# A change to a kernel

A Trainium2 kernel in Tile. Each change is traced through the code before it is run; then its result is given, and at the end why.

## The inputs

From the reference program:

~~~python
D_MODEL = 2048
BATCH = 1
SEQ = 256
DEPTH = 2
GRID_W = 64
CTX_LEN = 256
D_POOL = D_MODEL // 2
D_ATTN = D_MODEL // 2
D_MIX = D_POOL + D_ATTN
POOL_WINDOWS = (2, 4, 8, 16)
N_POOL_GROUPS = len(POOL_WINDOWS)
POOL_GROUP = D_POOL // N_POOL_GROUPS
DIFF_HEAD_DIM = 64
N_DIFF_HEADS = D_ATTN // (2 * DIFF_HEAD_DIM)
V_HEAD_DIM = 2 * DIFF_HEAD_DIM
ROPE_PAIRS = DIFF_HEAD_DIM // 4
ROPE_BASE = 10000.0
Q_BLOCK = 128
EPS = 1e-6
O_POOL_V = 0
O_POOL_G = O_POOL_V + D_POOL
O_Q = O_POOL_G + D_POOL
O_K = O_Q + D_ATTN
O_V = O_K + D_ATTN
O_ATTN_G = O_V + D_ATTN
D_IN = O_ATTN_G + D_ATTN
DEPTH_2 = 1
N_MEM = 256
RET_HEADS = 8
RET_QK_DIM = 128
RET_V_DIM = 256
D_RET_QK = RET_HEADS * RET_QK_DIM
D_RET_V = RET_HEADS * RET_V_DIM
RET_CHUNK = 128
RNN_WIDTH = D_MODEL
RNN_BLOCKS = 16
RNN_BLOCK = RNN_WIDTH // RNN_BLOCKS
RNN_CONV = 4
RG_C = 8.0
XA_HEADS = 4
XA_HEAD_DIM = D_MODEL // XA_HEADS
D_FF = 5632
FFN_CONV = 3
NORM_EPS = 1e-6
GN_EPS = 1e-5
MAX_POS_OFFSET = 1024
def setup_inputs(seed=0):
    out = dict(first_inputs(seed))
    for name, value in second_inputs(seed + 1).items():
        if name != "x":
            out[name + "_2"] = value
    return out
def setup_inputs(seed=0):
    import zlib
    import numpy as np
    out = dict(_drawn_inputs(seed))
    spreads = {}
    factors = {'norm_w': 3.715,
     'pool_scale': 5.678,
     'q_norm_w': 8.0,
     'k_norm_w': 8.0,
     'lambda_q1': 2.942,
     'lambda_q2': 2.676,
     'lambda_k2': 3.469,
     'subln_w': 20.636,
     'norm_mix_w_2': 8.0,
     'ret_gn_w_2': 54.577,
     'rnn_conv_b_2': 51.295,
     'rg_w_a_2': 2.829,
     'rg_b_a_2': 200.0,
     'rg_b_x_2': 64.0,
     'norm_xa_w_2': 37.03,
     'norm_mem_w_2': 36.611,
     'norm_ffn_w_2': 37.057,
     'ffn_conv_b_2': 64.0,
     'final_norm_w_2': 20.086}
    for name, (base, spread) in spreads.items():
        noise = np.random.default_rng([zlib.crc32(name.encode()), seed]).standard_normal(out[name].shape)
        drawn = base * np.exp(spread * noise) if base else spread * noise
        out[name] = __import__('jax').numpy.asarray(drawn.astype(out[name].dtype))
    for name, factor in factors.items():
        out[name] = (out[name] * factor).astype(out[name].dtype)
    return out
~~~

## The kernel

This version passes the check below. Parts that the changes do not touch are left out, as marked.

~~~python
import math
from collections import deque
from contextlib import ExitStack
import numpy as np
import concourse.bass as bass
import concourse.tile as tile
from concourse import mybir
F32 = mybir.dt.float32
F32R = mybir.dt.float32r
I32 = mybir.dt.int32
AF = mybir.ActivationFunctionType
ALU = mybir.AluOpType
PSUM = bass.MemoryType.PSUM
DRAM = bass.MemoryType.DRAM
P = 128
D = 2048
KT = D // P
T = 256
EPS = 1e-6
GN_EPS = 1e-5
RG_C = 8.0
D_FF = 5632
O_POOL_V, O_POOL_G, O_Q, O_K, O_V, O_G = 0, 1024, 2048, 3072, 4096, 5120
POOL_WINDOWS = (2, 4, 8, 16)
RSQRT_MAGIC = 0x5F3759DF
ROUND_MAGIC = 12582912.0
XA_SCALE = 512 ** -0.5
def shape_constants():
    c = {}
    c["c_ident"] = np.eye(P, dtype=np.float32)
    c["c_ones"] = np.ones((P, P), np.float32)
    sel = np.zeros((P, 2), np.float32)
    for g in range(4):
# ... lines 34 to 39 left out
    row, col = (t // 64).astype(f32), (t % 64).astype(f32)
    ar, ac = row[:, None] * inv, col[:, None] * inv
    cs = np.concatenate([np.cos(ar), np.cos(ar), np.cos(ac), np.cos(ac)], 1)
    sn = np.concatenate([-np.sin(ar), np.sin(ar), -np.sin(ac), np.sin(ac)], 1)
    c["c_rope"] = np.stack([cs, sn], 0).astype(f32).reshape(2, 2, P, 64)
    edge = np.zeros((4, 2, 8), np.float32)
    for g, w in enumerate(POOL_WINDOWS):
        h = w // 2
        for i in range(h):
            edge[g, 0, i] = 1.0 / (i + h)
            edge[g, 1, i] = 1.0 / min(w, h + (h - i))
    c["c_edge"] = edge.reshape(64)
    m = np.arange(P)[:, None]
    n = np.arange(2 * P)[None, :]
    dec = np.zeros((8, P, 2 * P), np.float32)
    for h in range(8):
        gamma = 1.0 - 2.0 ** (-5.0 - h)
        dec[h] = np.where(n >= m, gamma ** np.maximum(n - m, 0).astype(np.float64) * P ** -0.5, 0.0)
    c["c_decay"] = dec
    c["c_invf"] = f32(10000.0) ** (-np.arange(0, 64, dtype=f32) * f32(2.0) / f32(P))
    return c
class Side:
    def __init__(self):
        self.q = deque()
    def add(self, gen):
        self.q.append(gen)
    def pump(self, n=1):
        while n > 0 and self.q:
            try:
                next(self.q[0])
                n -= 1
            except StopIteration:
                self.q.popleft()
    def drain(self, gen=None):
        while self.q and (gen is None or gen in self.q):
            self.pump(1)
def build(nc, tc, I, out, stop=None, probe=None):
    with ExitStack() as ctx:
        _build(ctx, nc, tc, I, out, stop, probe)
def _build(ctx, nc, tc, I, out, stop, probe):
    pe, dve, act, pool, sp = nc.tensor, nc.vector, nc.scalar, nc.gpsimd, nc.sync
    NST, NW = 6, 5
    PRI_E = 300
    cst = ctx.enter_context(tc.tile_pool(name="cst", bufs=1))
    wst = ctx.enter_context(tc.tile_pool(name="wst", bufs=NST))
    wsp = ctx.enter_context(tc.tile_pool(name="wsp", bufs=NW))
    blkp = ctx.enter_context(tc.tile_pool(name="blk", bufs=24))
    s2p = ctx.enter_context(tc.tile_pool(name="s2", bufs=11))
    smp = ctx.enter_context(tc.tile_pool(name="sm", bufs=32))
    accp = ctx.enter_context(tc.tile_pool(name="acc", bufs=4, space=PSUM))
    psp = ctx.enter_context(tc.tile_pool(name="ps", bufs=2, space=PSUM))
    tpp = ctx.enter_context(tc.tile_pool(name="tp", bufs=2, space=PSUM))
    drp = ctx.enter_context(tc.tile_pool(name="dr", bufs=1, space=DRAM))
    def blk(shape, dt=F32):
        return blkp.tile(list(shape), dt, tag="blk", name="blk")
    def s2(shape, dt=F32):
        return s2p.tile(list(shape), dt, tag="s2", name="s2")
    def sm(n):
        if n <= 8:
            return smp.tile([P, n], F32, tag="sm", name="sm")
        return smp.tile([P, n], F32, tag="sml", name="sml", bufs=6)
    def acc(shape=(P, 512)):
        return accp.tile(list(shape), F32, tag="acc", name="acc")
    def ps(shape=(P, 512)):
        return psp.tile(list(shape), F32, tag="ps", name="ps")
    def tp(shape=(P, 512)):
        return tpp.tile(list(shape), F32, tag="tp", name="tp")
    def const(shape, name, dt=F32):
        return cst.tile(list(shape), dt, tag=name, name=name)
    def dram(shape, name):
        return drp.tile(list(shape), F32, tag=name, name=name)
    def mm(o, l, r, start, stop):
        pe.matmul(o, l, r, start=start, stop=stop, skip_group_check=True)
    def tt(o, a, b, op, eng=dve):
        eng.tensor_tensor(out=o, in0=a, in1=b, op=op)
    def stt(o, a, s, b, op0, op1, eng=dve):
        eng.scalar_tensor_tensor(out=o, in0=a, scalar=s, in1=b, op0=op0, op1=op1)
    def ts(o, a, s1, op0, s2_=None, op1=None, eng=dve):
        if op1 is None:
            eng.tensor_scalar(out=o, in0=a, scalar1=s1, scalar2=None, op0=op0)
        else:
            eng.tensor_scalar(out=o, in0=a, scalar1=s1, scalar2=s2_, op0=op0, op1=op1)
    def actf(o, a, f, **kw):
        act.activation(out=o, in_=a, func=f, **kw)
    MUL, ADD, SUB = ALU.mult, ALU.add, ALU.subtract
    def flat2(t):
        names = "abcd"[:len(t.shape) - 1]
        return t.rearrange(f"p {' '.join(names)} -> p ({' '.join(names)})")
    def bc(ap, axis, n):
        u = ap.unsqueeze(axis)
        shape = list(u.shape)
        shape[axis] = n
        return u.to_broadcast(shape)
    def rstd(ss, k, inv_n, eps):
        v, y, t = sm(k), sm(k), sm(k)
        ts(v, ss, inv_n, MUL, eps, ADD)
        ts(y.bitcast(I32), v.bitcast(I32), 1, ALU.logical_shift_right)
        ts(y.bitcast(I32), y.bitcast(I32), -1, MUL, RSQRT_MAGIC, ADD)
        for _ in range(3):
            tt(t, y, y, MUL)
            stt(t, t, -0.5, v, MUL, MUL)
            stt(y, t, 1.5, y, ADD, MUL)
        return y
    units = []
    def w_loads(w, rows, cols):
        n0, res = 0, []
        for c0, n in cols:
            res.append((n0, n, w[rows[0]:rows[1], c0:c0 + n].rearrange("(k p) n -> p k n", p=P)))
            n0 += n
        return res
    def plan_w(key, w, cols, groups=range(4)):
        for u, g in enumerate(groups):
            units.append(("w", (key, u), w_loads(w, (g * 512, (g + 1) * 512), cols)))
    def plan_ada(l, i):
        c, g = divmod(i, 4)
        units.append(("a", ("ada", l, i), w_loads(I["w_ada"][l], (g * 512, (g + 1) * 512), [(c * 512, 512)])))
    class Stream:
        def __init__(self):
            self.pos = self.loaded = self.splitted = 0
            self.st, self.w = {}, {}
        def _loads(self):
            while self.loaded < 2 * len(units):
                j = self.loaded - NST
                if j >= 0 and not (j < self.pos or (units[j // 2][0] == "w" and j < self.splitted)):
                    break
                t = wst.tile([P, 2, 512], F32, tag="st", name="st")
                i, h = divmod(self.loaded, 2)
                for n0, n, src in units[i][2]:
                    sp.dma_start(t[:, :, n0:n0 + n], src[:, 2 * h:2 * h + 2])
                self.st[self.loaded] = t
                self.loaded += 1
        def prefetch(self):
            self._loads()
        def _ahead(self):
            while self.splitted < self.loaded:
                j = self.splitted
                if units[j // 2][0] == "w":
                    if len(self.w) == NW:
                        break
                    st = self.st.pop(j)
                    hi = wsp.tile([P, 2, 512], F32R, tag="hi", name="hi")
                    lo = wsp.tile([P, 2, 512], F32R, tag="lo", name="lo")
                    act.copy(hi, st)
                    tt(lo, st, hi.bitcast(F32), SUB)
                    self.w[j] = (hi, lo)
                self.splitted += 1
                self._loads()
        def half(self, key, h):
            j = self.pos
            assert j % 2 == h and units[j // 2][1] == key, (units[j // 2][1], key)
            self._loads()
            self._ahead()
            self.pos += 1
            return self.st.pop(j) if units[j // 2][0] == "a" else self.w.pop(j)
    W = Stream()
    side = Side()
    heads = Side()
    N_FIRST = 6
    L0_ada = [(0, i) for i in range(32, 48)] + [(1, i) for i in range(48)]
    def plan():
        for i in range(N_FIRST):
            plan_ada(0, i)
        for i in range(28):
            c, u = divmod(i, 4)
            g = c % 4
            nm = "xa_w_k_2" if c < 4 else "xa_w_v_2"
            units.append(("w", ((nm, g), u), w_loads(I[nm][0], (u * 512, (u + 1) * 512), [(g * 512, 512)])))
            if i + N_FIRST < 32:
                plan_ada(0, i + N_FIRST)
        for l in range(2):
            a = len(units)
            for hp in range(4):
                plan_w(("qk", l, hp), I["w_in"][l], [(O_Q + hp * 256, 256), (O_K + hp * 256, 256)])
                plan_w(("vg", l, hp), I["w_in"][l], [(O_V + hp * 256, 256), (O_G + hp * 256, 256)])
            for g in range(4):
                plan_w(("pool", l, g), I["w_in"][l], [(O_POOL_V + g * 256, 256), (O_POOL_G + g * 256, 256)])
            for c in range(4):
                plan_w(("wout", l, c), I["w_out"][l], [(c * 512, 512)], (2, 3, 0, 1))
            if l == 0:
                ws = units[a:]
                del units[a:]
                for w, (al, ai) in zip(ws, L0_ada):
                    units.append(w)
                    plan_ada(al, ai)
                plan_w(("xa_w_v_2", 3), I["xa_w_v_2"][0], [(3 * 512, 512)])
        w2 = I["w_in_2"][0]
        for p_ in range(4):
            plan_w(("rqk", p_), w2, [(p_ * 256, 256), (1024 + p_ * 256, 256)])
            plan_w(("rv", p_), w2, [(2048 + p_ * 512, 512)])
            plan_w(("rg", p_), w2, [(4096 + p_ * 512, 512)])
        for c in range(4):
            plan_w(("xr", c), w2, [(6144 + c * 512, 512)])
            plan_w(("yr", c), w2, [(8192 + c * 512, 512)])
            plan_w(("ga", c), w2, [(10240 + c * 512, 512)])
            plan_w(("pret", c), I["w_proj_ret_2"][0], [(c * 512, 512)])
        for c in range(4):
            plan_w(("gb", c), w2, [(12288 + c * 512, 512)])
            plan_w(("prnn", c), I["w_proj_rnn_2"][0], [(c * 512, 512)])
        for c in range(4):
            plan_w(("mix", c), I["w_mix_out_2"][0], [(c * 512, 512)])
        for c in range(4):
            plan_w(("xq", c), I["xa_w_q_2"][0], [(c * 512, 512)])
        for c in range(4):
            plan_w(("xo", c), I["xa_w_o_2"][0], [(c * 512, 512)])
        for h0, h1 in FFN_HALVES:
            for j in range(h0 // 2, h1 // 2):
                plan_w(("up", j), I["ffn_w_up_2"][0], [(j * 256, 256), (D_FF + j * 256, 256)])
            for c in range(4):
                plan_w(("down", h0, c), I["ffn_w_down_2"][0], [(c * 512, 512)], range(h0 // 4, h1 // 4))
    FFN_HALVES = ((0, 24), (24, 44))
    plan()
    def gemm(key, nu, outs, acts, kts, hook):
        for u in range(nu):
            first, last = u == 0, u == nu - 1
            for h in range(2):
                whi, wlo = W.half((key, u), h)
                for mode, o, tk, wc, fb in outs:
                    for j in range(2):
                        ah, al = acts(kts[4 * u + 2 * h + j])
                        ah, al = ah[:, tk], al[:, tk]
                        wh, wl = whi[:, j, wc], wlo[:, j, wc]
                        if mode == "A":
                            seq = ((ah, wh), (ah, wl), (al, wh))
                        else:
                            seq = ((wh, ah), (wh, al), (wl, ah))
                        e = h + j
                        for n, (l, r) in enumerate(seq):
                            mm(o, l, r, first and e == 0 and n == 0 and fb, last and e == 2 and n == 2)
                hook(u, h)
    sl = slice
    def outs_B(banks, tk, wcol0=0, n=None):
        res, i = [], 0
        for b in banks:
            for j in range(b.shape[1]):
                res.append(("B", b[:, j], tk, sl(wcol0 + i * P, wcol0 + (i + 1) * P), j == 0))
                i += 1
        return res
    XALL = sl(0, T)
    ident = const([P, P], "ident")
    identr = const([P, P], "identr", F32R)
    ones = const([P, P], "ones")
    selt = const([P, 2], "sel")
    edge = const([P, 64], "edge")
    sp.dma_start(ident, I["c_ident"])
    act.copy(identr, ident)
    cs = const([P, 2 * KT + 30], "cs")
    pool.memset(cs, 0.0)
    vrows = [
        ("c", I["c"].rearrange("o (k p) -> (o k) p", p=P)),
        ("c_ctx", I["c_ctx"].rearrange("(k p) -> k p", p=P)),
        ("norm_mem", I["norm_mem_w_2"].rearrange("o (k p) -> (o k) p", p=P)),
        ("gn", I["ret_gn_w_2"].rearrange("o (k p) -> (o k) p", p=P)),
        ("norm_w", I["norm_w"].rearrange("l (k p) -> (l k) p", p=P)),
        ("b_ada", I["b_ada"].rearrange("l (k p) -> (l k) p", p=P)),
        ("pool_scale", I["pool_scale"].rearrange("l (k p) -> (l k) p", p=P)),
        ("subln", I["subln_w"]),
# ... lines 296 to 310 left out
    ngr = (tot + P - 1) // P
    vcol = const([P, ngr * P], "vcol")
    def vc(nm, i, n=1):
        return vcol[:, voff[nm] + i:voff[nm] + i + n]
    def load_rows(g, vr):
        pos = 0
        for nm, ap in vrows:
            r, n = 0, ap.shape[0]
            while r < n:
                o = pos % P
                k = min(n - r, P - o)
                if pos // P == g:
                    (pool if g else (sp if nm in ("c", "c_ctx") else act)).dma_start(vr[o:o + k], ap[r:r + k])
                pos += k
                r += k
    def load_vectors():
        for g in range(ngr):
            rows = min(P, tot - g * P)
            if g:
                vr = s2([P, P])
                load_rows(g, vr)
            else:
                vr = vr0
            t = tp([P, P])
            pe.transpose(t[:, :rows], vr[:rows], ident[:rows, :rows])
            act.copy(vcol[:, g * P:g * P + rows], t[:, :rows])
            yield
    mods = [const([P, 48, 2], f"mod{l}") for l in range(2)]
    Acoef = [const([P, KT, 2], f"Ac{l}") for l in range(2)]
    ada_acc = {}
    def ada_unit(l, i):
        c, g = divmod(i, 4)
        st = [W.half(("ada", l, i), h) for h in range(2)]
        b = tp()
        for j in range(4):
            k = 2 * (4 * g + j)
            mm(b[32 * j:32 * j + 32], cs[:, k:k + 32], st[j // 2][:, j % 2], True, True)
        if g == 0:
            ada_acc[0] = s2([P, 512])
            act.copy(ada_acc[0], b)
        else:
            tt(ada_acc[0], ada_acc[0], b, ADD)
        if g == 3:
            side.add(ada_fin(l, c, ada_acc[0]))
    def ada_fin(l, c, a):
        yield
        b = tp([P, 4, 2])
        for n in range(4):
            mm(b[:, n], a[:, n * P:(n + 1) * P], selt, True, True)
        tt(mods[l][:, 4 * c:4 * c + 4], b, bc(vc("b_ada", 48 * l + 4 * c, 4), 2, 2), ADD)
        if c in (4, 5, 6, 7):
            k = 4 * (c - 4)
            stt(Acoef[l][:, k:k + 4], mods[l][:, 4 * c:4 * c + 4], 1.0,
                bc(vc("norm_w", 16 * l + k, 4), 2, 2), ADD, MUL)
    def bcast_free(r, nt, dst):
        dg = s2([P, nt, P])
        for t in range(nt):
            ts(dg[:, t], ident, r[:, t:t + 1], MUL)
        b = tp([P, nt * P])
        for t in range(nt):
            mm(b[:, t * P:(t + 1) * P], ones, dg[:, t], True, True)
        act.copy(dst, b)
    def token_sums(ssacc, nt):
        b = tp([P, nt])
        for t in range(nt):
            mm(b[:, t:t + 1], ssacc[:, t * P:(t + 1) * P], ones[:, 0:1], True, True)
        return b
    XT = dram([KT // 2, P, 2, 512], "XT")
    KTD = dram([KT // 2, P, 2, T], "KTD")
    VD = dram([2, P, D], "VD")
    MEMD = dram([KT // 2, P, 2, T], "MEMD")
    def token_loads(srcs, half):
        res = []
        for s in srcs:
            t = blk([P, 1024])
            act.dma_start(t, s[:, half * 1024:(half + 1) * 1024])
            res.append(t)
        return res
    def tok_tiles(a):
        return [a[0, t * P:(t + 1) * P] for t in range(2)]
    mem_acts = [None] * 8
    rbm = const([P, 512], "rb")
    vr0 = s2([P, P])
    load_rows(0, vr0)
    W.prefetch()
    mem_tok = [token_loads(tok_tiles(I["mem_2"]), i) for i in range(2)]
    def mem_prep():
        h = mem_tok
        ss = sm(4)
        junk = blk([P, 1024])
        for t in range(2):
            for i in range(2):
                actf(junk, h[i][t], AF.Square, accum_out=ss[:, 2 * t + i:2 * t + i + 1])
        s_ = sm(2)
        tt(s_, ss[:, 0::2], ss[:, 1::2], ADD)
        r = rstd(s_, 2, 1.0 / D, EPS)
        rb = rbm[:, 0:T]
        bcast_free(r, 2, rb)
        for k2 in range(8):
            b = tp([P, 2, T])
            for j in range(2):
                k = 2 * k2 + j
                for t in range(2):
                    pe.transpose(b[:, j, t * P:(t + 1) * P], h[k // 8][t][:, (k % 8) * P:(k % 8 + 1) * P], ident)
            u = s2([P, 2, T])
            a = blk([P, 2, 2, T], F32R)
            for j in range(2):
                stt(u[:, j], b[:, j], vc("norm_mem", 2 * k2 + j), rb, MUL, MUL)
            act.copy(a[:, :, 0], u)
            tt(a[:, :, 1], u, a[:, :, 0].bitcast(F32), SUB)
            pool.dma_start(MEMD[k2], u)
            mem_acts[k2] = a
    def pair_acts(lst):
        return lambda k: (lst[k // 2][:, k % 2, 0], lst[k // 2][:, k % 2, 1])
    xT = [None] * 8
    def x_prep():
        srcs = tok_tiles(I["ctx"]) + tok_tiles(I["x"])
        ss = sm(8)
        for half in range(2):
            h = token_loads(srcs, half)
            for t in range(4):
                junk = s2([P, 512])
                junk2 = s2([P, 512])
                s_ = sm(2)
                actf(junk, h[t][:, :512], AF.Square, accum_out=s_[:, 0:1])
                actf(junk2, h[t][:, 512:], AF.Square, accum_out=s_[:, 1:2])
                tt(ss[:, 4 * half + t:4 * half + t + 1], s_[:, 0:1], s_[:, 1:2], ADD)
                if t % 2:
                    yield
            for k2 in range(4):
                o = blk([P, 2, 512])
                for j in range(2):
                    k = 2 * k2 + j
                    b = tp()
                    for t in range(4):
                        pe.transpose(b[:, t * P:(t + 1) * P], h[t][:, k * P:(k + 1) * P], ident)
                    act.copy(o[:, j], b)
                xT[4 * half + k2] = o
                yield
        s_ = sm(4)
        tt(s_, ss[:, 0:4], ss[:, 4:8], ADD)
        r = rstd(s_, 4, 1.0 / D, EPS)
        yield
        bcast_free(r, 4, rbm)
    def startup():
        vecs = load_vectors()
        next(vecs)
        act.dma_start(ones, I["c_ones"])
        act.dma_start(selt, I["c_sel"])
        for j, nm in enumerate(("c", "c_ctx")):
            actf(cs[:, j:2 * KT:2], vc(nm, 0, KT), AF.Silu)
        for i in range(N_FIRST):
            ada_unit(0, i)
        mem_prep()
        side.add(vecs)
        side.add(x_prep())
        i = [N_FIRST]
        def hook(u, h):
            side.pump(1)
            if h:
                if i[0] < 32:
                    ada_unit(0, i[0])
                    i[0] += 1
                if i[0] == 20:
                    side.drain()
                    layer_tables(0)
        am = pair_acts(mem_acts)
        for g in range(4):
            banks = [acc((P, 2, T)) for _ in range(2)]
            gemm(("xa_w_k_2", g), 4, outs_B(banks, XALL), am, range(KT), hook)
            for t, b in enumerate(banks):
                o = s2([P, 2, T])
                act.copy(o, b)
                pool.dma_start(KTD[2 * g + t], o)
        for g in range(3):
            mem_v(g, am, hook)
    def mem_v(g, am, hook):
        banks = [acc() for _ in range(2)]
        outs = [("A", banks[t], sl(t * P, (t + 1) * P), sl(0, 512), True) for t in range(2)]
        gemm(("xa_w_v_2", g), 4, outs, am, range(KT), hook)
        for t, b in enumerate(banks):
            o = s2([P, 512])
            act.copy(o, b)
            pool.dma_start(VD[t, :, g * 512:(g + 1) * 512], o)
    def mem_reload(k2):
        u = s2([P, 2, T])
        pool.dma_start(u, MEMD[k2])
        a = blk([P, 2, 2, T], F32R)
        act.copy(a[:, :, 0], u)
        tt(a[:, :, 1], u, a[:, :, 0].bitcast(F32), SUB)
        mem_acts[k2] = a
    lamt = const([P, 2], "lam")
    CW = const([P, 2, 2, 64], "CW")
    SW = const([P, 2, 2, 64], "SW")
    WQK = const([P, 2, 64], "WQK")
    subl = const([P, 2], "subl")
    eng_edge = act
    act.dma_start(edge, I["c_edge"].partition_broadcast(P))
    def lam_init(l):
        return 0.8 - 0.6 * math.exp(-0.3 * l)
    def layer_tables(l):
        lv = s2([P, 4, 64])
        for i, nm in enumerate(("lambda_q1", "lambda_k1", "lambda_q2", "lambda_k2")):
            act.dma_start(lv[:, i], I[nm][l].partition_broadcast(P))
        act.dma_start(WQK[:, 0], I["q_norm_w"][l].partition_broadcast(P))
        act.dma_start(WQK[:, 1], I["k_norm_w"][l].partition_broadcast(P))
        rt = s2([P, 2, 2, 64])
        for i in range(2):
            act.dma_start(rt[:, i], I["c_rope"][i].rearrange("t p d -> p t d"))
        pr = s2([P, 2, 64])
        tt(pr, lv[:, 0::2], lv[:, 1::2], MUL)
        e = sm(4)
        dve.tensor_reduce(out=e[:, 0:2], in_=pr, op=ADD, axis=mybir.AxisListType.X)
        actf(e[:, 2:4], e[:, 0:2], AF.Exp)
        tt(e[:, 0:1], e[:, 3:4], e[:, 2:3], SUB)
        ts(lamt[:, l:l + 1], e[:, 0:1], -lam_init(l), ADD)
        ts(subl[:, l:l + 1], vc("subln", l), 1.0 - lam_init(l), MUL)
        for tx in range(2):
            tt(CW[:, tx], bc(rt[:, 0, tx], 1, 2), WQK, MUL)
            sv = SW[:, tx].rearrange("p q (e s i) -> p q e s i", e=2, s=2)
            wv = WQK.rearrange("p q (e s i) -> p q e s i", e=2, s=2)
# ... lines 532 to 535 left out
    def seg(j):
        return sl(0, T) if j == 1 else sl(T, 2 * T)
    def make_h(l, k, xk):
        u = s2([P, 512])
        a = blk([P, 2, 512], F32R)
        for j in (1, 0):
            s_ = seg(j)
            B = mods[l][:, k, j:j + 1]
            stt(u[:, s_], xk[:, s_], Acoef[l][:, k, j:j + 1], rbm[:, s_], MUL, MUL)
            actf(a[:, 0, s_], u[:, s_], AF.Identity, bias=B)
            stt(a[:, 1, s_], u[:, s_], B, a[:, 0, s_].bitcast(F32), ADD, SUB)
        return a
    class Layer:
        pass
    def layer(l, hT):
        full = l == 0
        M = dram([KT, P, 512], "M0") if full else dram([KT // 2, P, 2, T], "M1")
# ... lines 553 to 555 left out
        def hook(u, h):
            if full and h:
                ada_unit(*L0_ada[nada[0]])
                nada[0] += 1
            heads.pump(1)
            side.pump(1)
        tg = sl(0, 512) if full else sl(T, 512)
        KTS = list(range(KT))
        def qk_chunk(hp):
            outs, banks = [], {}
            if full:
                for t in range(4):
                    banks[t] = acc()
                    outs.append(("A", banks[t], tok[t], sl(0, 512), True))
            else:
                for t in (2, 3):
                    banks[t] = acc()
                    outs.append(("A", banks[t], tok[t], sl(0, 512), True))
                b = acc()
                for t in (0, 1):
# ... lines 576 to 578 left out
            order = (0, 1, 2, 3) if full else (2, 3, 0, 1)
            raw, ss = {}, sm(32)
            if not full:
                pool.memset(ss, 1.0)
            for t in order:
                w = 512 if full or t >= 2 else T
                g = w // 64
                raw[t] = s2p.tile([P, w], F32, tag="raw", name="raw", bufs=4)
                with tc.high_priority(offset=PRI_E):
                    act.copy(raw[t], banks[t])
                    actf(banks[t], banks[t], AF.Square)
                    dve.tensor_reduce(out=ss[:, 8 * t:8 * t + g], in_=banks[t].rearrange("p (g d) -> p g d", d=64),
                                      op=ADD, axis=mybir.AxisListType.X)
            return qk_post(hp, raw, ss, order)
        qS, kS, kL, vS, gS = {}, {}, {}, {}, {}
        def qk_post(hp, raw, ss, order):
            r = rstd(ss, 32, 1.0 / 64, EPS)
            qS[hp] = [blk([P, 2, 512], F32R) for _ in range(2)]
            kS[hp] = [blk([P, 2, 512], F32R) for _ in range(2)]
            kL[hp] = blk([P, 2, 512], F32R)
            yield
            for t in order:
# ... lines 601 to 604 left out
                a3 = a.rearrange("p (g d) -> p g d", d=64)
                tt(a3, a3, bc(r[:, 8 * t:8 * t + g], 2, 64), MUL)
                if t >= 2:
                    t2 = s2([P, 512])
                    for q in range(2):
                        h4 = [x[:, 256 * q:256 * q + 256].rearrange("p (h e s i) -> p h e s i", h=4, e=2, s=2)
                              for x in (a, t2)]
                        c4 = SW[:, t - 2, q].rearrange("p (e s i) -> p e s i", e=2, s=2)
                        for s_ in range(2):
                            tt(h4[1][:, :, :, s_], h4[0][:, :, :, 1 - s_], bc(c4[:, :, s_], 1, 4), MUL)
                    av = a.rearrange("p (q h d) -> p q h d", q=2, d=64)
                    tt(av, av, bc(CW[:, t - 2], 2, 4), MUL)
                    tt(a, a, t2, ADD)
                else:
                    av = a.rearrange("p (q h d) -> p q h d", q=nq, d=64)
                    tt(av, av, bc(WQK[:, 2 - nq:2], 2, 4), MUL)
                yield
                hn = a.rearrange("p (q h n d) -> p q h n d", q=nq, h=2, n=2)
                ak = hn[:, nq - 1]
                ks = s2([P, 2, 2, 2, 64], F32R)
                act.copy(ks, bc(ak, 3, 2))
                kl = s2([P, 2, 2, 64], F32R)
                tt(kl, ak, ks[:, :, :, 0].bitcast(F32), SUB)
                if nq == 2:
                    qs = s2([P, 2, 4, 64], F32R)
                    act.copy(qs[:, :, 0::3], hn[:, 0])
                    tt(qs[:, :, 1:3], hn[:, 0], qs[:, :, 0::3].bitcast(F32), SUB)
                yield
                for src, dst in ((qs, qS[hp]), (ks, kS[hp])) if nq == 2 else ((ks, kS[hp]),):
                    b = tp([P, 2, 2, P])
                    for i in range(4):
                        pe.transpose(b[:, i // 2, i % 2].bitcast(F32R),
                                     flat2(src)[:, i * P:(i + 1) * P], identr)
                    for hh in range(2):
                        (act.copy if dst is qS[hp] else dve.tensor_copy)(dst[hh][:, :, tok[t]], b[:, hh])
                b = tp([P, 2, P])
                for i in range(2):
                    pe.transpose(b[:, i].bitcast(F32R), flat2(kl)[:, i * P:(i + 1) * P], identr)
                act.copy(kL[hp][:, :, tok[t]], b)
                yield
        def vg_chunk(hp):
            vb = [acc((P, 2, T)) for _ in range(2)]
            outs = []
            for t in range(4):
                outs.append(("A", vb[t // 2][:, t % 2], tok[t], sl(0, T), t % 2 == 0))
            if full:
                gb = [acc((P, 1, 512)) for _ in range(2)]
            else:
                gb = [acc((P, 2, T))]
            outs += outs_B(gb, tg, T)
            gemm(("vg", l, hp), 4, outs, ha, KTS, hook)
            v = blk([P, 4, T])
            g = blk([P, 2, 512 if full else T])
            with tc.high_priority(offset=PRI_E):
                for t in range(2):
                    act.copy(v[:, 2 * t:2 * t + 2], vb[t])
                if full:
                    for i in range(2):
                        actf(g[:, i], gb[i][:, 0], AF.Silu)
                else:
                    actf(g, gb[0], AF.Silu)
            vS[hp], gS[hp] = v, g
        def merged_out(k, src):
            if full:
                pool.dma_start(M[k], src)
            else:
                pool.dma_start(M[k // 2, :, k % 2], src)
        def attn(hp):
            qts = (0, 1, 2, 3) if full else (2, 3)
            nq = len(qts)
            jobs = [(hh, i) for hh in range(2) for i in range(nq)]
            stt_ = {}
            def S(hh, i):
                qt = qts[i]
                nk = T if qt < 2 else 512
                p = []
                mx, sums = sm(2), sm(2)
                for n in range(2):
                    b = ps()
                    r_ = sl(64 * n, 64 * n + 64)
                    mm(b[:, :nk], qS[hp][hh][:, n, tok[qt]], kS[hp][hh][:, n, 0:nk], True, False)
                    mm(b[:, :nk], qS[hp][hh][r_, n, tok[qt]], kL[hp][r_, hh, 0:nk], False, True)
                    dve.tensor_reduce(out=mx[:, n:n + 1], in_=b[:, :nk], op=ALU.max, axis=mybir.AxisListType.X)
                    p.append(b)
                nb = sm(2)
                ts(nb, mx, -0.125, MUL)
                e = []
                for n in range(2):
                    x_ = s2([P, nk])
                    actf(x_, p[n][:, :nk], AF.Exp, scale=0.125, bias=nb[:, n:n + 1], accum_out=sums[:, n:n + 1])
                    e.append(x_)
                rs, c1 = sm(2), sm(1)
                dve.reciprocal(out=rs, in_=sums)
                tt(c1, rs[:, 1:2], lamt[:, l:l + 1], MUL)
                ts(e[1], e[1], c1, MUL)
                stt(e[0], e[0], rs[:, 0:1], e[1], MUL, ADD)
                stt_[hh, i] = (e[0], nk // P)
            def Tr(hh, i):
                a, nk = stt_[hh, i]
                b = tp([P, nk, P])
                for k in range(nk):
                    pe.transpose(b[:, k], a[:, k * P:(k + 1) * P], ident)
                aT = s2([P, nk, P])
                act.copy(aT, b)
                stt_[hh, i] = (aT, nk)
            o4, so = {}, {}
            def AV(hh, i):
                aT, nk = stt_.pop((hh, i))
                if i == 0:
                    o4[hh], so[hh] = s2([P, nq, P]), sm(nq)
                b = tp([P, P])
                for k in range(nk):
                    mm(b, aT[:, k], vS[hp][:, k, hh * P:(hh + 1) * P], k == 0, k == nk - 1)
                dve.tensor_copy(o4[hh][:, i], b)
                actf(b, b, AF.Square, accum_out=so[hh][:, i:i + 1])
            def fin1(hh):
                r = rstd(so[hh], nq, 1.0 / P, EPS)
                tt(o4[hh], o4[hh], bc(r, 2, P), MUL)
            def fin2(hh):
                b = tp([P, nq * P])
                for i in range(nq):
                    pe.transpose(b[:, i * P:(i + 1) * P], o4[hh][:, i], ident)
                m = s2([P, nq * P])
                stt(m, b, subl[:, l:l + 1], gS[hp][:, hh], MUL, MUL)
                merged_out(8 + 2 * hp + hh, m)
# ... lines 730 to 833 left out
        def last_hook(u, h):
            hook(u, h)
            if h and u < 3:
                heads.drain()
                side.drain()
                msplit(order[u])
# ... lines 840 to 846 left out
        def late():
            msplit(order[3])
            yield
# ... lines 850 to 857 left out
    def out_proj(l, ma, hook, lt):
# ... lines 859 to 861 left out
        for c in range(4):
            if full:
                banks = [acc((P, 1, 512)) for _ in range(4)]
            else:
                banks = [acc((P, 2, T)) for _ in range(2)]
            src = [s2([P, 2, T]) for _ in range(0 if full else 2)]
            for i, t in enumerate(src):
                pool.dma_start(t, R[0][2 * c + i])
            def hk(u, h):
                hook(u, h)
                if u == 2 and h:
                    side.drain(lt)
                if full and c == 3 and h and u < 2:
                    for k2 in range(4 * u, 4 * u + 4):
                        mem_reload(k2)
            gemm(("wout", l, c), 4, outs_B(banks, sl(0, 512) if full else XALL), lambda k: ma[k], kts, hk)
            if full:
                for i, b in enumerate(banks):
                    k = 4 * c + i
                    if i % 2 == 0:
                        xn = blk([P, 2, 512])
                        res.append(xn)
                        xo = blk([P, 2, 512])
                        pool.dma_start(xo, XT[k // 2])
                    for j in (1, 0):
                        stt(xn[:, i % 2, seg(j)], b[:, 0, seg(j)], mods[l][:, 32 + k, j:j + 1],
                            xo[:, i % 2, seg(j)], MUL, ADD)
                    square_sum(xn[:, i % 2], k == 0)
                    if i % 2:
                        pool.dma_start(R[0][k // 2], xn[:, :, T:])
            else:
                resid_evac(c, banks, src, [mods[l][:, 32 + 4 * c + i, 0:1] for i in range(4)], 1, "norm_mix", res)
        return res
    ssacc = const([P, 512], "ssacc")
    def square_sum(x, first):
        if first:
            actf(ssacc, x, AF.Square)
        else:
            q = s2([P, 512])
            actf(q, x, AF.Square)
            tt(ssacc, ssacc, q, ADD, pool)
    def resid_evac(c, banks, src, gates, dst, nw, acts):
        for i, b in enumerate(banks):
            pair = 2 * c + i
            xn = s2([P, 2, T])
            if gates is None:
                tt(xn, b, src[i], ADD)
            else:
                for j in range(2):
                    stt(xn[:, j], b[:, j], gates[2 * i + j], src[i][:, j], MUL, ADD)
            a = blk([P, 2, 2, T], F32R)
            for j in range(2):
                w = vc(nw, 2 * pair + j)
                actf(a[:, j, 0], xn[:, j], AF.Identity, scale=w)
                stt(a[:, j, 1], xn[:, j], w, a[:, j, 0].bitcast(F32), MUL, SUB)
            pool.dma_start(R[dst][pair], xn)
            square_sum(xn.rearrange("p a b -> p (a b)"), pair == 0)
            acts.append(a)
    rcol = const([P, 2], "rcol")
    def norm_gen():
        s_ = s2([P, T])
        tt(s_, ssacc[:, 0:T], ssacc[:, T:], ADD)
        yield
        r = rstd(token_sums(s_, 2), 2, 1.0 / D, EPS)
        dve.tensor_copy(rcol, r)
        yield
        bcast_free(rcol, 2, rbm[:, 0:T])
        yield
    startup()
    side.drain()
    hT = {}
    R = [dram([KT // 2, P, 2, T], f"R{i}") for i in range(4)]
    for k in range(KT):
        hT[k] = make_h(0, k, xT[k // 2][:, k % 2])
    for k in range(KT // 2):
        pool.dma_start(XT[k], xT[k])
    if stop == "h0":
        for k in range(KT):
            sp.dma_start(probe[k], hT[k].bitcast(F32))
        return
    res = layer(0, hT)
    if stop == "merged0":
        return
    if stop == "x0":
        for k in range(KT // 2):
            sp.dma_start(probe[k], res[k])
        return
    side.drain()
    def x_rstd():
        r = rstd(token_sums(ssacc, 4), 4, 1.0 / D, EPS)
        yield
        bcast_free(r, 4, rbm)
    side.add(x_rstd())
    mem_v(3, pair_acts(mem_acts), lambda u, h: side.pump(1))
    for k in range(KT):
        hT[k] = make_h(1, k, res[k // 2][:, k % 2])
    if stop == "h1":
        for k in range(KT):
            sp.dma_start(probe[k], hT[k].bitcast(F32))
        return
# ... lines 962 to 964 left out
    if stop == "x1":
        for k in range(KT // 2):
            t = s2([P, 2, T])
            pool.dma_start(t, R[1][k])
            sp.dma_start(probe[k], t)
        return
    def hook_s(u, h):
        side.pump(1)
    hact = pair_acts(hw)
    rb = rbm[:, 0:T]
    KTS = range(KT)
    def evac_rb(banks, dst):
        for i, b in enumerate(banks):
            tt(dst[:, 2 * i:2 * i + 2], b, bc(rb, 1, 2), MUL)
    def rotary_tables(dst):
        pi_ = smp.tile([P, 2], I32, tag="posi", name="posi", bufs=1)
        act.dma_start(pi_, I["positions_2"][0].rearrange("(t p) -> p t", p=P))
        pf = sm(2)
        dve.tensor_copy(pf, pi_)
        fr = s2([P, 64])
        act.dma_start(fr, I["c_invf"].partition_broadcast(P))
        ang, k, kh, m = (s2([P, 2, 64]) for _ in range(4))
        for t in range(2):
            ts(ang[:, t], fr, pf[:, t:t + 1], MUL)
        ts(k, ang, 1.0 / (2 * math.pi), MUL, ROUND_MAGIC, ADD)
        ts(k, k, ROUND_MAGIC, SUB)
        ts(kh, k, 1.0 / 4096, MUL, ROUND_MAGIC, ADD)
        ts(kh, kh, ROUND_MAGIC, SUB, 4096.0, MUL)
        tt(k, k, kh, SUB)
        rest = 2 * math.pi
        for n in range(3):
            c = math.ldexp(round(math.ldexp(rest, 9 + 12 * n)), -9 - 12 * n) if n < 2 else rest
            rest -= c
            stt(ang, kh, -c, ang, MUL, ADD)
            stt(ang, k, -c, ang, MUL, ADD)
        lim = 3.1415925
        ts(ang, ang, lim, ALU.min, -lim, ALU.max)
        sn = s2([P, 2, 64])
        actf(sn, ang, AF.Sin)
        ts(ang, ang, math.pi / 2, ADD)
        ts(m, ang, math.pi, ALU.is_gt, -2 * math.pi, MUL)
        tt(ang, ang, m, ADD)
        ts(ang, ang, lim, ALU.min, -lim, ALU.max)
        co = s2([P, 2, 64])
        actf(co, ang, AF.Sin)
# ... lines 1010 to 1024 left out
        def hk(u, h):
            side.pump(1)
            if p_ == 0 and u == 2:
                side.drain(ng)
# ... lines 1029 to 1105 left out
    def split(a, o):
        act.copy(a[:, :, 0], o)
        tt(a[:, :, 1], o, a[:, :, 0].bitcast(F32), SUB)
# ... lines 1109 to 1116 left out
    def lru_table():
        lam = vc("lam", 0, KT)
        z, d, q, a_ = (smp.tile([P, KT], F32, tag=f"lt{i}", name="lt", bufs=1) for i in range(4))
        ts(z, lam, -1.0, MUL)
        tt(a_, z, lam, ALU.max)
        actf(q, a_, AF.Exp, scale=-1.0)
# ... lines 1123 to 1135 left out
    RN = dram([KT // 2, P, 2, T], "RN")
    MT = dram([KT // 2, P, 2, T], "MT")
# ... lines 1138 to 1187 left out
        actf(a2, a2, AF.Sqrt, scale=-1.0)
# ... lines 1189 to 1221 left out
    def rnn_split(ks):
        for k in ks:
            t = s2([P, 2, T])
            pool.dma_start(t, RN[k])
            a = blk([P, 2, 2, T], F32R)
            split(a, t)
            rnn_acts.append(a)
            yield
# ... lines 1230 to 1243 left out
    if stop == "mg":
        for k in range(8):
            sp.dma_start(probe[k], mg[k].bitcast(F32))
        return
    def resid_gemm(key, acts, src, dst, nw, out_acts, after=None):
        for c in range(4):
            xin = [s2([P, 2, T]) for _ in range(2)]
            for i, t in enumerate(xin):
                pool.dma_start(t, R[src][2 * c + i])
            banks = [acc((P, 2, T)) for _ in range(2)]
            gemm((key, c), 4, outs_B(banks, XALL), acts, KTS, hook_s)
            resid_evac(c, banks, xin, None, dst, nw, out_acts)
            if after:
                after(c)
# ... lines 1258 to 1275 left out
        def hk(u, h):
            side.pump(1)
            if hd == 0 and u == 2:
                side.drain(ng)
# ... lines 1280 to 1350 left out
        def hk(u, h):
            side.pump(1)
            if j == 0 and u == 2:
                side.drain(ng)
# ... lines 1355 to 1402 left out
    s_ = sm(2)
# ... lines 1404 to 1412 left out
_INS = [
# ... lines 1414 to 1420 left out
def kernel(**inputs):
# ... lines 1422 to 1427 left out
    for name, a in given.items():
        arrays[f"in_{name}_dram"] = a
        I[name] = nc.dram_tensor(f"in_{name}_dram", a.shape, mybir.dt.from_np(a.dtype), kind="ExternalInput").ap()
    o = nc.dram_tensor("out_0_dram", (1, T, D), F32, kind="ExternalOutput").ap()
# ... lines 1432 to 1436 left out
~~~

## The check

Each version is built for the chip and then run in the instruction-level simulator with its race detector on. The run must end, and the outputs must be finite and agree with the reference within bounds. A version can fail by a data race, a semaphore race, a deadlock, NaN or inf, wrong values, a read of memory that it has not written, or a refusal by the build. The simulator fills memory that was never written with NaN and refuses most reads of bytes that still belong to an earlier tile. Tile gives a tile its slot at its first write; tiles of one tag take their slots in the order in which the code first writes them, while other ready work may be reordered; a deadlock over slots is found when the kernel is built.

## Change 1, to the kernel above

~~~diff
--- before.py
+++ after.py
@@ -194,7 +194,7 @@
     W = Stream()
     side = Side()
     heads = Side()
-    N_FIRST = 6
+    N_FIRST = 2
     L0_ada = [(0, i) for i in range(32, 48)] + [(1, i) for i in range(48)]
     def plan():
         for i in range(N_FIRST):
@@ -390,22 +390,14 @@
         return [a[0, t * P:(t + 1) * P] for t in range(2)]
     mem_acts = [None] * 8
     rbm = const([P, 512], "rb")
+    rbk = const([P, T], "rbk")
+    rmem = const([P, 2], "rmem")
     vr0 = s2([P, P])
     load_rows(0, vr0)
     W.prefetch()
     mem_tok = [token_loads(tok_tiles(I["mem_2"]), i) for i in range(2)]
     def mem_prep():
         h = mem_tok
-        ss = sm(4)
-        junk = blk([P, 1024])
-        for t in range(2):
-            for i in range(2):
-                actf(junk, h[i][t], AF.Square, accum_out=ss[:, 2 * t + i:2 * t + i + 1])
-        s_ = sm(2)
-        tt(s_, ss[:, 0::2], ss[:, 1::2], ADD)
-        r = rstd(s_, 2, 1.0 / D, EPS)
-        rb = rbm[:, 0:T]
-        bcast_free(r, 2, rb)
         for k2 in range(8):
             b = tp([P, 2, T])
             for j in range(2):
@@ -415,11 +407,22 @@
             u = s2([P, 2, T])
             a = blk([P, 2, 2, T], F32R)
             for j in range(2):
-                stt(u[:, j], b[:, j], vc("norm_mem", 2 * k2 + j), rb, MUL, MUL)
+                w = vc("norm_mem", 2 * k2 + j)
+                actf(u[:, j], b[:, j], AF.Copy, scale=w)
             act.copy(a[:, :, 0], u)
             tt(a[:, :, 1], u, a[:, :, 0].bitcast(F32), SUB)
             pool.dma_start(MEMD[k2], u)
             mem_acts[k2] = a
+        ss = sm(4)
+        junk = blk([P, 1024])
+        for t in range(2):
+            for i in range(2):
+                actf(junk, h[i][t], AF.Square, accum_out=ss[:, 2 * t + i:2 * t + i + 1])
+        s_ = sm(2)
+        tt(s_, ss[:, 0::2], ss[:, 1::2], ADD)
+        r = rstd(s_, 2, 1.0 / D, EPS)
+        dve.tensor_copy(rmem, r)
+        bcast_free(r, 2, rbk)
     def pair_acts(lst):
         return lambda k: (lst[k // 2][:, k % 2, 0], lst[k // 2][:, k % 2, 1])
     xT = [None] * 8
@@ -480,7 +483,7 @@
             gemm(("xa_w_k_2", g), 4, outs_B(banks, XALL), am, range(KT), hook)
             for t, b in enumerate(banks):
                 o = s2([P, 2, T])
-                act.copy(o, b)
+                tt(o, b, bc(rbk, 1, 2), MUL)
                 pool.dma_start(KTD[2 * g + t], o)
         for g in range(3):
             mem_v(g, am, hook)
@@ -490,7 +493,7 @@
         gemm(("xa_w_v_2", g), 4, outs, am, range(KT), hook)
         for t, b in enumerate(banks):
             o = s2([P, 512])
-            act.copy(o, b)
+            actf(o, b, AF.Copy, scale=rmem[:, t:t + 1])
             pool.dma_start(VD[t, :, g * 512:(g + 1) * 512], o)
     def mem_reload(k2):
         u = s2([P, 2, T])
@@ -633,13 +636,12 @@
                 for src, dst in ((qs, qS[hp]), (ks, kS[hp])) if nq == 2 else ((ks, kS[hp]),):
                     b = tp([P, 2, 2, P])
                     for i in range(4):
-                        pe.transpose(b[:, i // 2, i % 2].bitcast(F32R),
-                                     flat2(src)[:, i * P:(i + 1) * P], identr)
+                        mm(b[:, i // 2, i % 2], flat2(src)[:, i * P:(i + 1) * P], identr, True, True)
                     for hh in range(2):
                         (act.copy if dst is qS[hp] else dve.tensor_copy)(dst[hh][:, :, tok[t]], b[:, hh])
                 b = tp([P, 2, P])
                 for i in range(2):
-                    pe.transpose(b[:, i].bitcast(F32R), flat2(kl)[:, i * P:(i + 1) * P], identr)
+                    mm(b[:, i], flat2(kl)[:, i * P:(i + 1) * P], identr, True, True)
                 act.copy(kL[hp][:, :, tok[t]], b)
                 yield
         def vg_chunk(hp):
~~~

### Trace

1. The hunks in order.
 - `N_FIRST` 6 → 2: the unit plan, the up-front `ada_unit` calls, the start of `i` in `hook`.
 - New consts `rbk` [P,256] and `rmem` [P,2], 1032 bytes per partition.
 - `mem_prep`: the sums move behind the k2 loop; the loop scales by `norm_mem` alone on ScalarE; results go to `rmem` and `rbk`, no longer to `rbm`.
 - K evacuation: `tt(o, b, bc(rbk, 1, 2), MUL)`.
 - `mem_v` evacuation: scale `rmem[:, t:t + 1]`.
 - `qk_post`: six transposes become matmuls against `identr`, tag `tp`.

2. `N_FIRST`, planned side. `plan` emits ada 0 and 1, then for `i in range(28)` one w unit and `if i + N_FIRST < 32: plan_ada(0, i + N_FIRST)`. Trip 0 gives ada 2, trip 13 gives ada 15, trip 27 gives ada 29. The guard never stops it, so ada 30 and 31 of layer 0 are not planned. With 6, trip 25 gave ada 31 and the guard stopped trips 26 and 27.

3. Consumer side: does `W.half` assert? Startup calls `ada_unit(0, 0)` and `(0, 1)`, then `i = [2]`. The hook runs with `h` true once per w unit: four K groups and three V groups of four units, 28 calls. Call 1 takes ada 2, call 14 takes ada 15, call 28 takes ada 29 and leaves `i[0]` at 30. Each follows its w unit, as planned, so the key assertion holds. The next planned unit is `("qk", 0, 0)` followed by ada (0, 32), since `L0_ada` begins at `range(32, 48)`. The 64 w units of layer 0 (32 + 16 + 16) pair with the 64 entries. The stream stays aligned and nothing notices the gap.

4. Who then does 30 and 31? `c, g = divmod(i, 4)` puts units 28 to 31 in c = 7. `ada_unit` queues `ada_fin` only at `if g == 3`, which for c = 7 is i = 31. Units 28 and 29 accumulate in `ada_acc[0]`; unit 32 has g = 0 and replaces that tile. So `ada_fin(0, 7, ...)` never runs. It alone would write `mods[0][:, 28:32]` and, through `c in (4, 5, 6, 7)` with k = 12, `Acoef[0][:, 12:16]`.

5. Are those columns read? After startup, `for k in range(KT): hT[k] = make_h(0, k, ...)` runs. For k = 12, `stt(u[:, s_], xk[:, s_], Acoef[l][:, k, j:j + 1], rbm[:, s_], MUL, MUL)` takes `Acoef[0][:, 12, j]` as its scalar. `Acoef` comes from `const` with no memset; its printed writer covers columns 0:4, 4:8 and 8:12 for c = 4, 5, 6. The tile itself has a slot, so allocation does not object, but bytes 96 to 127 of each partition's 128 are unwritten. Does `side.drain()` before the loop close it? No: it only runs queued generators, and this one was never queued. The read meets unwritten memory in k = 12 to 15 on every schedule.

6. Does the lower start also upset the drain at `i[0] == 20`? It now comes at the 18th hook call rather than the 14th; `side.drain()` and `layer_tables(0)` run once there. Closed.

7. `mem_prep`, loop. `vc("norm_mem", ...)` lies in rows 32 to 47 of `vrows`, hence in group 0, which `next(vecs)` copies before the call. `actf(u[:, j], b[:, j], AF.Copy, scale=w)` reads PSUM and a [P,1] scale, both allowed on ScalarE; the Trainium skill (ScalarE: Activation LUTs) gives scale as an immediate or a per-partition pointer. It does not say whether the builder treats Copy differently, so that stays open and carries no finding.

8. `mem_prep`, tail. `h[i][t]` stays allocated until the Square passes, which Tile counts as accessors of those tiles. Blk slots: four tokens, eight `a`, one `junk`, 13 of 24. The rows of `ss` are all filled before `s_`, and `rmem` and `rbk` are written before the first evacuation reads them. `bcast_free(r, 2, rbk)` fills 256 columns, matching `rbk`. `x_prep` later writes `rbm` alone, so sharing ended. Closed.

9. Is the deferred scale the same mathematics? K has features on partitions and tokens on the free axis, so `bc(rbk, 1, 2)` [P,2,256] matches b [P,2,256]; b is the only PSUM input of that VectorE op. V has tokens on partitions, so `rmem[:, t:t + 1]` is the right column. `mem_reload` reads the unnormalised `MEMD`, and `mem_v(3, ...)` scales again by `rmem`, a const. Consistent.

10. `qk_post`: `mm(b[:, i // 2, i % 2], src block, identr, True, True)` gives src.T @ I, the transpose, in fp32; both operands are F32R. Each start clears written bits over the bank, but per the Trainium skill's PSUM page the data remain, and no later block accumulates. The four blocks fill 2 KiB, one bank. Closed.

11. Space. Printed pools: wst 24, wsp 40, blk 96, s2 23.4, raw 8 KiB, about 2 KiB of small tiles and about 13 KiB of consts, plus 1032 bytes. Roughly 207 KiB against about 208; the left-out constants prevent an exact total, and no overflow is shown.

12. Weighing. The build's assertions stay satisfied and the other hunks close, apart from the unseen points. The certain fault is step 5: `Acoef[0][:, 12:16]` is read without any writer, before anything downstream. NaN in the outputs would only be its consequence. The forecast is a failure through a read of memory never written.

Verdict before the run: it reads memory that it has not written, or goes out of bounds (chance of passing: 3 in 100).

### Result

The version read memory that it had not written, or went out of bounds.

~~~text
RuntimeError: Attempt to read data for sbuf tensor Ac0_96 (id: 15) accessed memory that's uninitialized
~~~

## Trying a fix

Steps 2, 4 and 5 found this: `Ac0_96` matches `Acoef[0]`, whose columns 12:16 lack a writer because units 30 and 31 vanish. Repair must plan and consume both before `("qk", 0, 0)`; doing so after the V groups retains `N_FIRST = 2`.

~~~diff
--- before.py
+++ after.py
@@ -207,4 +207,6 @@
             if i + N_FIRST < 32:
                 plan_ada(0, i + N_FIRST)
+        for i in range(28 + N_FIRST, 32):
+            plan_ada(0, i)
         for l in range(2):
             a = len(units)
@@ -488,4 +490,7 @@
         for g in range(3):
             mem_v(g, am, hook)
+        while i[0] < 32:
+            ada_unit(0, i[0])
+            i[0] += 1
     def mem_v(g, am, hook):
         banks = [acc() for _ in range(2)]
~~~

Units 30 and 31 now follow ada 29 in both plan and consumption, so unit 31 queues `ada_fin(0, 7)`, and the existing `side.drain()` runs it before `make_h`. No tile or pool is added, and three consecutive ada units fit the six `st` slots as the original start did. The `identr` matmuls and the deferred scales remain the risk, since the failed run may not have reached their outputs. Chance of passing: 86 in 100.

The patched version passed the check.

The run confirms the simulated values and clears the read; the patched version was not run on a chip. The patch cures the fault, keeps `N_FIRST = 2`, and gives up pairing units 30 and 31 with w units. By count `N_FIRST = 4` would also cover the 32 units, since 4 + 28 = 32, but it does four units up front instead of two. "No tile or pool is added" is false for tiles: those units take four `st` and two `tp` tiles, `ada_fin` another `tp`.

## Why change 1 failed

The rule that decides the case is that bytes which a VectorE instruction reads need a writer before the read, those of a per-partition scalar operand included. It comes from the code and from the simulator's refusal of unwritten bytes. Before the change, the sum 6 + 28 = 34 covered the 32 units, and the `< 32` guards stopped the surplus. A chip would likely scale the last four k-tiles by whatever those bytes hold and give wrong values; that was not run.

The trace in hindsight. Steps 2 to 5 decided it; the counts 29, 28 and 64 and the bytes 96 to 127 recount correctly. Step 1's "six transposes become matmuls" is false as a general count. There are two call sites, and with `nq == 2` a token tile issues 4 + 4 + 2 = 10; six holds for `nq == 1`. It does not touch the finding.

Step 7's doubt, whether the builder accepts `AF.Copy` with a column scale, was settled by the failing version, which was built and stopped only at a read in the simulator. Step 11's space question is settled too, since both versions were built and ran, though its total rested partly on left-out constants.

Steps 9 and 10 are borne out by the patched version, which passed with the deferred scales and the `identr` matmuls in place.

To carry over. When a constant sets both how many work units are done up front and the offset of a fixed-length loop that does the rest, add up start plus trips against the required total; a planner and a consumer that fall short together pass an assertion that only compares the one with the other.
